# A change to a kernel

A Trainium2 kernel in Tile. Each change is traced through the code before it is run; then its result is given, and at the end why.

## The inputs

From the reference program:

~~~python
D_MODEL = 1024
BATCH = 1
SEQ = 256
DEPTH = 2
CHUNK = 64
Q_BLOCK = 128
N_HEADS = 4
HEAD_DIM = 128
BRANCH_W = N_HEADS * HEAD_DIM
RET_DK = HEAD_DIM
RET_DV = HEAD_DIM
GLA_DK = HEAD_DIM // 2
GLA_DV = HEAD_DIM
GLA_LOWRANK = 16
GLA_TAU = 16.0
FOX_D = HEAD_DIM
N_BRANCH = 3
D_FF = 2816
CONV_W = 3
ROPE_BASE = 10000.0
EPS = 1e-6
IN_SPLITS = (
    N_HEADS * RET_DK, N_HEADS * RET_DK, N_HEADS * RET_DV, N_HEADS * RET_DV,
    N_HEADS * GLA_DK, N_HEADS * GLA_DK, N_HEADS * GLA_DV, GLA_LOWRANK, N_HEADS * GLA_DV,
    N_HEADS * FOX_D, N_HEADS * FOX_D, N_HEADS * FOX_D, N_HEADS,
)
IN_W = sum(IN_SPLITS)
F32 = jnp.float32
DEPTH_2 = 4
N_MIXERS = 4
N_A = (DEPTH_2 + 3) // 4
N_B = (DEPTH_2 + 2) // 4
N_C = (DEPTH_2 + 1) // 4
N_D = DEPTH_2 // 4
A_HEADS = 4
A_DV = D_MODEL // A_HEADS
A_DK = A_DV // 2
A_CHUNK = 64
A_IN = 2 * A_HEADS * A_DK + 2 * A_HEADS * A_DV + 2 * A_HEADS
B_HEAD_DIM = 64
B_Q_HEADS = D_MODEL // B_HEAD_DIM
B_KV_HEADS = B_Q_HEADS // 8
def setup_inputs(seed=0):
    out = dict(first_inputs(seed))
    for name, value in second_inputs(seed + 1).items():
        if name != "x":
            out[name + "_2"] = value
    return out
def setup_inputs(seed=0):
    import zlib
    import numpy as np
    out = dict(_drawn_inputs(seed))
    spreads = {}
    factors = {'norm1_g': 5.105,
     'norm2_g': 5.948,
     'b_gla_a': 6.857,
     'b_fox_f': 7.097,
     'ret_norm_g': 8.0,
     'gla_norm_g': 8.0,
     'q_norm_g': 8.0,
     'k_norm_g': 8.0,
     'b_mg': 8.0,
     'b_conv': 8.0,
     'ada_b_2': 5.1,
     'mlstm_norm_2': 64.0,
     'swa_sinks_2': 8.0,
     'hgrn_lower_bounds_2': 5.799,
     'hgrn_norm_2': 8.0,
     'diff_norm_2': 87.958}
    for name, (base, spread) in spreads.items():
        noise = np.random.default_rng([zlib.crc32(name.encode()), seed]).standard_normal(out[name].shape)
        drawn = base * np.exp(spread * noise) if base else spread * noise
        out[name] = jnp.asarray(drawn.astype(out[name].dtype))
    for name, factor in factors.items():
        out[name] = (out[name] * factor).astype(out[name].dtype)
    return out
~~~

## The kernel

This version passes the check below. Parts that the changes do not touch are left out, as marked.

~~~python
import math
from contextlib import ExitStack
import numpy as np
import concourse.bass as bass
import concourse.tile as tile
from concourse import mybir
F32 = mybir.dt.float32
F32R = mybir.dt.float32r
BF16 = mybir.dt.bfloat16
I32 = mybir.dt.int32
AF = mybir.ActivationFunctionType
ALU = mybir.AluOpType
# ... lines 13 to 15 left out
S = 256
# ... lines 17 to 38 left out
def dense_specs():
    specs = []
    def add(name, kt, get, blocks):
        specs.append(dict(name=name, kt=kt, get=get, blocks=blocks))
    def tiles(name, kt, n, get, group=4):
# ... lines 44 to 55 left out
        for at, lo, n in pieces:
            out[:, at:at + n] = w[:, lo:lo + n]
        return out
    for l in range(2):
# ... lines 60 to 68 left out
        if l:
            for n, at in (("fq", FQ), ("fk", FK), ("fv", FV), ("gv", GV)):
# ... lines 71 to 115 left out
    at = 0
# ... lines 117 to 143 left out
def col_layout():
    names = []
    for l in range(2):
        names += [(f"n1{l}", 8), (f"n2{l}", 8), (f"ba{l}", 48), (f"rn{l}", 4), (f"gn{l}", 1),
                  (f"qn{l}", 1), (f"kn{l}", 1), (f"bmg{l}", 24), (f"cw{l}", 66), (f"cb{l}", 22),
                  (f"bf{l}", 1), (f"wa2{l}", 256)]
# ... lines 150 to 152 left out
    at, off = 0, {}
# ... lines 154 to 157 left out
def pack_cols(x):
# ... lines 159 to 163 left out
    for l in range(2):
        put(f"n1{l}", x["norm1_g"][l]); put(f"n2{l}", x["norm2_g"][l]); put(f"ba{l}", x["b_ada"][l])
        put(f"rn{l}", x["ret_norm_g"][l]); put(f"gn{l}", x["gla_norm_g"][l])
        put(f"qn{l}", x["q_norm_g"][l]); put(f"kn{l}", x["k_norm_g"][l])
# ... lines 168 to 170 left out
        out[:16, off[f"wa2{l}"]:off[f"wa2{l}"] + 256] = x["w_gla_a2"][l]
        out[16, off[f"wa2{l}"]:off[f"wa2{l}"] + 256] = x["b_gla_a"][l]
# ... lines 173 to 183 left out
def constants():
# ... lines 185 to 187 left out
    tabs["ident"] = np.eye(128)
# ... lines 189 to 195 left out
    same = (j // 64) == (i // 64)
    before = (j // 64) < (i // 64)
# ... lines 198 to 201 left out
        dd.append(np.concatenate([m[:128, :], m[128:, 128:]], 1))
    ret = np.concatenate(dd[:2] + [ret[0]] + dd[2:] + [ret[1]], 1).astype(np.float32)
    tabs["upper"] = np.where((p[:, None] > c[None, :]) & (p[:, None] // 64 == c[None, :] // 64), 1.0 / 16, 0.0)
    tabs["ind"] = np.where(p[:, None] // 64 == np.arange(2)[None, :], 1.0 / 16, 0.0)
    tabs["ntri"] = np.concatenate([np.where(p[:, None] <= c[None, :], -1.0, 0.0), np.full((128, 128), -1.0)], 1)
    s32, t32 = (p % 32)[:, None], np.arange(32)[None, :]
    lv = [s32 == t32]
    for L in (1, 2, 4, 8, 16):
        lv.append(((s32 // L) % 2 == 0) & (t32 // L == s32 // L + 1))
    tabs["hmask"] = np.concatenate([np.tile(m, (1, 2)) for m in lv], 1).astype(np.float64)
    inv8 = np.power(np.float32(500000.0), -np.arange(8, dtype=np.float32) * np.float32(2.0) / np.float32(16))
    tabs["inv8"] = np.broadcast_to(inv8[None, :], (128, 8))
    cm = np.where(c[None, :] > p[:, None], BIG, 0.0)
    masks = [np.eye(128), np.where(p[:, None] > c[None, :], BIG, 0.0), np.where(c[None, :] > p[:, None], 0.0, BIG), cm]
    tabs["masks"] = np.concatenate(masks, 1)
    off, at, out = {}, 0, []
    for n, v in tabs.items():
        off[n] = at
        at += v.shape[1]
        out.append(np.asarray(v, np.float32))
    return off, np.concatenate(out, 1), ret
class Kern:
    def __init__(self, ctx, tc, args, stop=None, tap=None):
        self.tc, self.nc, self.ctx = tc, tc.nc, ctx
        (self.x_d, self.c_d, self.pos_d, self.cols_d, self.const_d, self.ret_d, self.ada_d, self.w_d,
         self.out_d) = args
        self.stop = stop
        nc = self.nc
        self.co, ncols = col_layout()
        self.ko, kc, _ = constants()
        self.pc = ctx.enter_context(tc.tile_pool(name="pc", bufs=1))
        self.pw = ctx.enter_context(tc.tile_pool(name="pw", bufs=10))
        self.ph = ctx.enter_context(tc.tile_pool(name="ph", bufs=5))
# ... lines 235 to 241 stand in the diff
        self.si = 0
        self.bg = list(range(len(ADA_ORDER)))
        self.credit = 0.0
        self.fill = []
        self.loaded = []
        self.cols = self.pc.tile([128, ncols], F32, name="cols")
        nk = self.ko["masks"]
        self.const = self.pc.tile([128, nk], F32, name="const")
        self.masks = self.pc.tile([128, 512], BF16, name="masks")
        self.cb = self.pc.tile([128, D], F32, name="cb")
        self.X = [self.pc.tile([128, S], F32, name=f"X{f}") for f in range(8)]
        first = self.ko["upper"]
        self.silu_c(0)
        nc.scalar.dma_start(out=self.const[:, :first], in_=self.const_d[:, :first])
        self.posi = self.pc.tile([128, 2], I32, name="posi")
        nc.scalar.dma_start(out=self.cols[:, :self.co["rn0"]], in_=self.cols_d[:, :self.co["rn0"]])
        mf = self.t2()
        nc.scalar.dma_start(out=mf, in_=self.const_d[:, nk:nk + 512])
        nc.scalar.copy(self.masks, mf)
        for f in range(8):
            nc.scalar.dma_start(out=self.X[f], in_=self.x_d[:, f])
        nc.scalar.dma_start(out=self.posi, in_=self.pos_d)
        self.Z = [self.pc.tile([128, 2, 129], F32, name=f"Z{f}") for f in range(8)]
        for z in self.Z:
            nc.vector.memset(z[:, :, 128:129], 1.0)
        self.mod = [self.pc.tile([128, 48], F32, name=f"mod{l}") for l in range(6)]
        self.junk = self.pc.tile([128, D], BF16, name="junk")
    def silu_c(self, b):
        for lo in (0, 512):
            th, cv = self.t2(), self.t2()
            self.nc.sync.dma_start(out=cv, in_=self.c_d[b:b + 1, lo:lo + 512].to_broadcast([128, 512]))
            self.nc.scalar.activation(out=th, in_=cv, func=AF.Tanh, scale=0.5)
            self.nc.vector.scalar_tensor_tensor(out=self.cb[:, lo:lo + 512], in0=th, scalar=1.0, in1=cv,
                                                op0=ALU.add, op1=ALU.mult)
    def rest_of_inputs(self):
        nc = self.nc
        first, nk = self.ko["upper"], self.ko["masks"]
# ... lines 279 to 285 left out
    def k(self, name, n, lo=0):
        o = self.ko[name] + lo
        return self.const[:, o:o + n]
    def mask(self, name, n=128):
        o = {"ident": 0, "cmT": 128, "band": 256, "cm": 384}[name]
        return self.masks[:, o:o + n]
    def col(self, name, i=0, n=1):
        o = self.co[name] + i
        return self.cols[:, o:o + n]
# ... lines 295 to 299 left out
    def t1(self, shape=(128, S), dt=F32):
        return self.p1.tile(list(shape), dt, tag="t1", name="t1")
    def tt(self, shape):
        n = shape[1] if len(shape) == 2 else shape[1] * shape[2]
        if n >= 64:
            t = self.t1()[:, :n]
            return t if len(shape) == 2 else t.rearrange("p (a b) -> p a b", a=shape[1])
        return self.pt.tile(list(shape), F32, tag="n%d" % n, name="nr")
    def dps(self):
        return self.psd.tile([128, 512], F32, tag="d", name="dps")
    def mps(self):
        return self.psm.tile([128, 512], F32, tag="m", name="mps")
# ... lines 312 to 337 left out
    def modcols(self, l, g, add=0.0, f=0, n=8):
# ... lines 339 to 341 left out
        self.nc.vector.scalar_tensor_tensor(out=m, in0=m, scalar=add, in1=self.col(f"ba{l}", g * 8 + f, n),
# ... lines 343 to 350 left out
    def load_unit(self, lo):
# ... lines 352 to 359 left out
        for q in range(0, n, SPL):
            e = min(n, q + SPL)
            self.last = [
                nc.scalar.copy(h[:, q:e], raw[:, q:e]).ins,
                nc.vector.tensor_tensor(out=low[:, q:e], in0=raw[:, q:e], in1=h[:, q:e].bitcast(F32),
                                        op=ALU.subtract).ins]
        return (h, low)
    def blocks(self, n):
        pos = self.cpos
        u, r = divmod(pos, UNIT)
# ... lines 370 to 388 left out
        mm(pt, lhsT=h, rhs=x[:, 0], start=first, stop=False)
        mm(pt, lhsT=h, rhs=x[:, 1], start=False, stop=False)
        mm(pt, lhsT=low, rhs=x[:, 0], start=False, stop=last)
    def mm3n(self, pt, wb, x, sl, first, last):
        (h, low), mm = wb, self.nc.tensor.matmul
        mm(pt, lhsT=x[:, 0, sl], rhs=h, start=first, stop=False)
        mm(pt, lhsT=x[:, 0, sl], rhs=low, start=False, stop=False)
        mm(pt, lhsT=x[:, 1, sl], rhs=h, start=False, stop=last)
    def pinned(self):
        ctx = ExitStack()
        for ins in self.last:
            ctx.enter_context(self.tc.issue_after(ins))
        return ctx
    def step(self, n=1):
        for _ in range(n):
            if self.fill:
                self.fill.pop(0)()
    def drain(self):
        while self.fill:
            self.step()
    def dense_tile(self, xs, kt, pump):
        pt = self.dps()[:, :S]
        for kk in range(kt):
            self.mm3(pt, self.blocks(128), xs[kk], kk == 0, kk == kt - 1)
        self.pump(pump)
        return pt
    def dense_T(self, name, xs, evac, pump=0.5):
# ... lines 416 to 418 left out
        if group:
            ys = norm["y"] if norm else xs
            pts = [self.dps()[:, :ys[0].shape[2]] for _ in range(group)]
            for kk, f in group_order(kt, group):
                self.mm3(pts[f], self.blocks(128), ys[kk], kk == 0, kk == kt - 1)
                self.pump(pump / kt)
                if norm and (kk, f) == (kt - 3, group - 1):
# ... lines 426 to 442 left out
    def dense_N(self, name, xs, evac):
        s = self.begin(name)
        w, kt = s["width"], s["kt"]
        for c in range(s["n"]):
            bl = [self.blocks(w) for _ in range(kt)]
            for th in range(2):
                pt = self.dps()[:, :w]
                for kk in range(kt):
                    self.mm3n(pt, bl[kk], xs[kk], slice(th * 128, th * 128 + 128), kk == 0, kk == kt - 1)
                evac(c, th, pt)
                self.step(w // 256)
            self.pump(w / 170)
    def dense_together(self, name, x, evacs):
        s = self.begin(name)
        pts = []
        for i, (_, w) in enumerate(s["cs"]):
            pts.append([(self.dps() if i < 2 else self.mps())[:, :w] for _ in range(2)])
        xs, step = [], s["step"]
        for k0 in range(0, 8, step):
            xs += [x(k) for k in range(k0, k0 + step)]
            for (_, w), pp in zip(s["cs"], pts):
                for kk in range(k0, k0 + step):
                    wb = self.blocks(w)
                    for th in range(2):
                        self.mm3n(pp[th], wb, xs[kk], slice(th * 128, th * 128 + 128), kk == 0, kk == 7)
# ... lines 468 to 471 left out
    def rsqrt_n(self, v, n, out=None):
        e = self.nc.gpsimd
        y, t = self.tt([128, n]) if out is None else out, self.tt([128, n])
# ... lines 475 to 480 left out
        h = self.tt([128, n])
# ... lines 482 to 492 left out
    def stats(self, centred):
        w = 258 if centred else 256
        st = self.mps()[:, :w]
        self.nc.tensor.matmul(st, lhsT=self.mask("ident"), rhs=self.mask("cm", 1).to_broadcast([128, w]),
# ... lines 497 to 500 left out
        for th in range(2):
            self.nc.tensor.matmul(st[th], lhsT=z[:, th, 0:128], rhs=z[:, th], start=False, stop=(f == 7 and th == 1))
    def moments(self, st, centred, eps):
        nc = self.nc
        v, r = self.tt([128, 2]), self.tt([128, 4])
        for th in range(2):
            nc.vector.scalar_tensor_tensor(out=self.junk[:, 0:128], in0=st[th][:, 0:128], scalar=1.0 / D,
                                           in1=self.k("ident", 128), op0=ALU.mult, op1=ALU.mult,
                                           accum_out=v[:, th:th + 1])
        if centred:
            m, m2 = self.tt([128, 2]), self.tt([128, 2])
# ... lines 512 to 523 left out
    def spread(self, r, centred):
        nc = self.nc
        n = 4 if centred else 2
        bc = self.mps()[:, :n * 128]
        for i in range(n):
            nc.tensor.matmul(bc[:, i * 128:(i + 1) * 128], lhsT=r[:, i:i + 1].to_broadcast([128, 128]),
                             rhs=self.k("ident", 128), start=True, stop=True)
# ... lines 531 to 551 left out
    def fixer(self, rs, q):
        nc = self.nc
        def fix(pt):
            w, o = self.tt([128, 2]), self.t1()
# ... lines 556 to 562 left out
    def modulated(self, x, A, B, f, rs):
        nc = self.nc
        u = self.t1()
# ... lines 566 to 571 left out
    def transposed(self, src, n=2):
        pt = self.mps()[:, :S]
        for th in range(2):
            self.nc.tensor.transpose(pt[:, th * 128:(th + 1) * 128], src(th), self.k("ident", 128))
        return pt
    def head_stats(self, po, nh):
        nc = self.nc
        ss = self.tt([128, 2 * nh])
        w = po[0].shape[1] // nh
        for th in range(2):
# ... lines 582 to 590 left out
        for th in range(2):
# ... lines 592 to 598 left out
    def branch(self, on, nt, gcol, mul, at=None):
        nc, out = self.nc, []
        at = at or (lambda th, h: on[th][:, h * 128:(h + 1) * 128])
        for h in range(nt):
# ... lines 603 to 605 left out
            else:
                z = self.t1()
# ... lines 608 to 610 left out
    def silu(self, pt):
        t = self.t1()
# ... lines 613 to 616 left out
    def act(self, **kw):
        return self.nc.scalar.activation(**kw)
# ... lines 619 to 624 left out
    def log_sigmoid(self, out, z):
        nc = self.nc
        self.act(out=out, in_=z, func=AF.Abs)
        self.act(out=out, in_=out, func=AF.Exp, scale=-1.0)
        self.act(out=out, in_=out, func=AF.Ln, bias=1.0)
        return nc.vector.scalar_tensor_tensor(out=out, in0=z, scalar=0.0, in1=out, op0=ALU.min, op1=ALU.subtract)
    def rms_begin(self, l, g0, gname):
        A, B = self.modcols(l, g0 + 1, 1.0), self.modcols(l, g0)
        self.nc.vector.tensor_tensor(out=A, in0=A, in1=self.col(f"{gname}{l}", 0, 8), op=ALU.mult)
# ... lines 634 to 646 left out
    def hybrid(self, l, norm, last):
        nc = self.nc
        def rotated(name, xs):
            out, ab = [], {}
            def ev(f, pt):
                cs, sn = self.ret[0][:, 768:], self.ret[1][:, 768:]
                if f % 2 == 0:
                    a, b = self.t1(), self.t1()
# ... lines 655 to 657 left out
                else:
                    a, b = ab[0]
                    c, d = self.t1(), self.t1()
# ... lines 661 to 669 left out
        def evac_f(nm):
            def f(c, th, pt):
                t = self.t2()
                if nm not in fss:
                    fss[nm] = self.tt([128, 8])
# ... lines 675 to 686 left out
            return f
        def normed(nm, gcol):
            r = self.inv_rms(fss[nm], 8, 128, 1e-6)
            tT = [self.t2([128, 2, S]) for _ in range(2)]
            for th in range(2):
                t = fqk[nm, th]
                nc.vector.tensor_tensor(
                    out=t.rearrange("p (h w) -> p h w", h=4), in0=t.rearrange("p (h w) -> p h w", h=4),
                    in1=r[:, th * 4:(th + 1) * 4].unsqueeze(2).to_broadcast([128, 4, 128]), op=ALU.mult)
                pt = self.mps()
                for h in range(4):
                    nc.tensor.transpose(pt[:, h * 128:(h + 1) * 128], t[:, h * 128:(h + 1) * 128], self.k("ident", 128))
                for q in range(2):
                    self.act(out=tT[q][:, :, th * 128:(th + 1) * 128],
                                         in_=pt[:, q * 256:(q + 1) * 256].rearrange("p (h w) -> p h w", h=2),
                                         func=AF.Copy, scale=gcol)
            return tT
        def evac_to(out):
            def f(c, th, pt):
                t = self.t2()
                if th:
                    nc.vector.tensor_copy(t, pt)
                else:
                    nc.scalar.copy(t, pt)
                out.append(t)
            return f
        fv, gv = [], []
        evq, evk, evf, evg = evac_f("q"), evac_f("k"), evac_to(fv), evac_to(gv)
        if l == 0:
            hx = self.first_layer([lambda th, pt, e=e: e(0, th, pt) for e in (evq, evk, evf, evg)])
        else:
            rk, hx = rotated(f"rk{l}", norm)
        if l == 0:
# ... lines 720 to 728 stand in the diff
            nc.vector.memset(glr[0:32], 1.0)
            nc.scalar.copy(glr[0:16], pt[0:16])
            ins = self.act(out=ffr[32:36], in_=pt[32:36], func=AF.Identity, bias=self.col(f"bf{l}")[32:36]).ins
            with self.tc.issue_after(ins):
# ... lines 733 to 778 stand in the diff
            nc.tensor.matmul(sp, lhsT=lf[:, h:h + 1].to_broadcast([128, 128]),
                             rhs=self.k("ntri", 256)[:, 0:n], start=False, stop=False)
            if th:
                nc.tensor.matmul(sp[:, 128:256], lhsT=lf[:, 4 + h:5 + h].to_broadcast([128, 128]),
                                 rhs=self.k("ntri", 128), start=False, stop=False)
            nc.tensor.matmul(sp[:, n - 128:n], lhsT=self.mask("ident"), rhs=self.mask("cm"),
                             start=False, stop=True)
            nm = self.tt([128, 1])
            nc.vector.tensor_reduce(out=nm, in_=sp, axis=AX.X, op=ALU.max, negate=True)
            p = self.t1()
            self.act(out=p[:, :n], in_=sp, func=AF.Exp, bias=nm, accum_out=sums[:, th * 4 + h:th * 4 + h + 1])
            tp = self.mps()[:, :n]
            for j in range(th + 1):
                nc.tensor.transpose(tp[:, j * 128:(j + 1) * 128], p[:, j * 128:(j + 1) * 128], self.k("ident", 128))
            pT = self.t1()
            self.copy_to(pT[:, :n], tp)
            for j in range(th + 1):
                nc.tensor.matmul(pos[th][:, h * 128:(h + 1) * 128], lhsT=pT[:, j * 128:(j + 1) * 128],
                                 rhs=fv[j][:, h * 128:(h + 1) * 128], start=(j == 0), stop=(j == th))
        bf = []
        def fox_out():
# ... lines 800 to 812 stand in the diff
            t = self.t2()
            p4 = pt.rearrange("p (h w) -> p h w", h=4)
            nc.vector.tensor_reduce(out=m, in_=p4, axis=AX.X, op=ALU.add)
            nc.vector.tensor_scalar(out=m, in0=m, scalar1=1.0 / 128, scalar2=None, op0=ALU.mult)
            nc.vector.tensor_tensor(out=t.rearrange("p (h w) -> p h w", h=4), in0=p4,
                                    in1=m.unsqueeze(2).to_broadcast([128, 4, 128]), op=ALU.subtract)
            rv.append(t)
        self.dense_N(f"rv{l}", hx, evac_rv)
        if not l:
            rk, _ = rotated(f"rk{l}", hx)
        rq, _ = rotated(f"rq{l}", hx)
        def evac_gk(c, th, pt):
            nc.vector.tensor_tensor(out=kw[th], in0=pt, in1=kw[th], op=ALU.mult)
        self.dense_N(f"gk{l}", hx, evac_gk)
        self.drain()
        st = []
        def gla_state(p):
            kvp = [self.mps(), self.mps()]
            for n in range(4):
                c, a = n % 2, n // 2
                for s in range(2):
                    h = 2 * p + s
                    nc.tensor.matmul(kvp[c][s * 64:s * 64 + 64, a * 128:(a + 1) * 128],
                                     lhsT=kw[a][c * 64:c * 64 + 64, h * 64:h * 64 + 64],
                                     rhs=gv[a][c * 64:c * 64 + 64, h * 128:(h + 1) * 128], start=True, stop=True)
            t = self.t2()
            nc.vector.tensor_copy(t[:, 0:128], kvp[0][:, 0:128])
            for n in range(1, 4):
                nc.vector.scalar_tensor_tensor(out=t[:, n * 128:(n + 1) * 128], in0=t[:, (n - 1) * 128:n * 128],
                                               scalar=acol[:, p * 4 + n:p * 4 + n + 1],
                                               in1=kvp[n % 2][:, (n // 2) * 128:(n // 2 + 1) * 128],
                                               op0=ALU.mult, op1=ALU.add)
            st.append(t)
        gpos = []
        def gla_out(s):
            gpos.append(self.mps())
# ... lines 849 to 857 left out
        on = {}
        rpos = []
        def ret(h):
            if not rpos:
                rpos.extend([self.mps(), self.mps()])
# ... lines 863 to 878 left out
        self.fill = [lambda p=p: gla_state(p) for p in range(2)] + [lambda s=s: gla_out(s) for s in range(2)] + [
            lambda h=h: ret(h) for h in range(4)]
        self.fill.append(lambda: bg.extend(self.branch(on["g"], 4, lambda h: self.col(f"gn{l}"), sg, lambda th, h: on["g"][
            h % 2][:, (th * 2 + h // 2) * 128:(th * 2 + h // 2 + 1) * 128])))
        self.fill.append(lambda: br.extend(self.branch(on["r"], 4, lambda h: self.col(f"rn{l}", h), sr)))
        self.dense_T(f"gg{l}", hx, lambda f, pt: sg.append(self.silu(pt)))
# ... lines 885 to 887 left out
        self.dense_T(f"rg{l}", hx, lambda f, pt: sr.append(self.silu(pt)))
# ... lines 889 to 893 left out
        self.dense_T(f"mg{l}", hx, evac_mg)
# ... lines 895 to 898 left out
        for f in range(8):
            acc = None
            for n in range(3):
                pt = self.dense_tile(brs[n], 4, 0.25)
                i = f * 3 + n
                a = self.t1()
# ... lines 905 to 921 left out
        def evac_up(i, pt):
            f, second = divmod(i, 2)
            if not second:
                u = self.t1()
                self.act(out=u, in_=pt, func=AF.Identity, scale=self.col(f"cw{l}", 44 + f),
                                     bias=self.col(f"cb{l}", f))
                nc.vector.scalar_tensor_tensor(out=u[:, 1:], in0=pt[:, :S - 1], scalar=self.col(f"cw{l}", 22 + f),
                                               in1=u[:, 1:], op0=ALU.mult, op1=ALU.add)
                nc.vector.scalar_tensor_tensor(out=u[:, 2:], in0=pt[:, :S - 2], scalar=self.col(f"cw{l}", f),
# ... lines 931 to 947 left out
    def first_layer(self, evacs):
        nc = self.nc
        st = [self.mps()[:, :128] for _ in range(2)]
# ... lines 951 to 956 left out
        def x(f):
# ... lines 958 to 961 left out
            nc.vector.tensor_tensor(out=a, in0=a, in1=self.col("n10", f), op=ALU.mult)
# ... lines 963 to 966 left out
    def first_modulated(self, l):
# ... lines 968 to 970 left out
        for f in range(8):
            t = self.t2([128, 2, S], F32R)
            hf = self.t1()
# ... lines 974 to 980 left out
    def residual_norm(self, name, xs, i, s, nxt, defer=True):
# ... lines 982 to 984 left out
        lg, lb = self.col(f"lg{i}", s * 8, 8), self.col(f"lb{i}", s * 8, 8)
        if nxt:
            nl, ng = nxt
            A, B = self.modcols(nl, ng + 1, 1.0), self.modcols(nl, ng)
            c4 = self.pt.tile([128, 32], F32, tag="c4", name="c4", bufs=2)
# ... lines 990 to 1001 left out
        ns = self.t1()
        def two(ap):
            return ap.rearrange("p (a b) -> p a b", a=2)
        def evac(f, pt):
            nc.vector.scalar_tensor_tensor(out=z[f], in0=two(pt), scalar=G[:, f:f + 1], in1=two(self.X[f]),
                                           op0=ALU.mult, op1=ALU.add)
            if f == 0:
                sh = self.mps()[:, :S]
# ... lines 1010 to 1020 left out
        def tile(f, rs, q):
            normal(f, rs, q)
            t = self.t2([128, 2, S], F32R)
            u = self.t1()
# ... lines 1025 to 1042 left out
        hx = [t() for t in known()["after"]]
        for t in later:
            t()
        return hx
    def ffn(self, i, hx, nxt, defer):
# ... lines 1048 to 1057 left out
        self.dense_T(f"fi{i}", hx, evac, 0.4)
        return self.residual_norm(f"fo{i}", hid, i, 1, nxt, defer)
    def mlstm(self, hx):
        nc = self.nc
        ident = self.k("ident", 128)
        rows, lf, t0 = self.t1(), self.t1(), self.t1()
        nc.vector.memset(rows, 0.0)
        irow, F, G, one = self.t1(), self.t1(), self.t1(), self.t1()
        nc.vector.memset(one[0:4], 1.0)
        bg = self.col("bg")
        def evac_s(f, pt):
            self.act(out=irow[0:4], in_=pt[0:4], func=AF.Identity, bias=bg[0:4])
            self.act(out=t0[32:36], in_=pt[32:36], func=AF.Abs, bias=bg[32:36])
            self.act(out=t0[32:36], in_=t0[32:36], func=AF.Exp, scale=-1.0)
            self.act(out=t0[32:36], in_=t0[32:36], func=AF.Ln, bias=1.0)
            nc.vector.tensor_scalar(out=lf[32:36], in0=pt[32:36], scalar1=bg[32:36], scalar2=0.0,
                                    op0=ALU.add, op1=ALU.min)
            nc.vector.tensor_tensor(out=lf[0:4], in0=lf[32:36], in1=t0[32:36], op=ALU.subtract)
            nc.vector.tensor_tensor_scan(out=F[0:4], data0=one[0:4], data1=lf[0:4], initial=0.0,
# ... lines 1077 to 1080 left out
            nc.vector.tensor_tensor(out=lf[0:4], in0=F[0:4], in1=G[0:4], op=ALU.add)
            self.act(out=rows[32:36], in_=lf[0:4], func=AF.Exp, scale=-1.0)
            nc.vector.tensor_scalar(out=G[0:4], in0=G[0:4], scalar1=-1.0, scalar2=None, op0=ALU.mult)
        self.dense_T("ml_s", hx, evac_s)
        ac = self.pc.tile([128, 2, 36], F32, name="mlac")
        for th in range(2):
            pt = self.mps()[:, :36]
            nc.tensor.transpose(pt, rows[0:36, th * 128:(th + 1) * 128], ident[0:36, 0:36])
            nc.vector.tensor_copy(ac[:, th], pt)
        vn = [self.pv.tile([128, 4, 257], F32, tag="v", name="v") for _ in range(2)]
        for th in range(2):
# ... lines 1092 to 1094 left out
        self.dense_N("ml_v", hx, evac_v)
        E = []
        for h in range(4):
            e = self.t2([128, 384])
            ep = self.mps()[:, :384]
            nc.tensor.matmul(ep[:, 0:256], lhsT=ident[0:4, h:h + 1].to_broadcast([4, 128]), rhs=G[0:4], start=True, stop=False)
            nc.tensor.matmul(ep[:, 0:128], lhsT=self.mask("ident"), rhs=self.mask("cmT"), start=False, stop=True)
            nc.tensor.matmul(ep[:, 256:384], lhsT=ident[0:4, h:h + 1].to_broadcast([4, 128]), rhs=G[0:4, 128:256],
                             start=True, stop=False)
            nc.tensor.matmul(ep[:, 256:384], lhsT=self.mask("ident"), rhs=self.mask("cmT"), start=False, stop=True)
            self.act(out=e[:, 0:256], in_=ep[:, 0:256], func=AF.Exp, bias=ac[:, 0, h:h + 1])
            self.act(out=e[:, 256:384], in_=ep[:, 256:384], func=AF.Exp, bias=ac[:, 1, h:h + 1])
            E.append(e)
        qk = {}
        yn = [[None] * 4, [None] * 4]
        def head(h):
            q, kk = qk[2 * h], qk[2 * h + 1]
            sp = self.mps()[:, :384]
            nc.tensor.matmul(sp[:, 0:256], lhsT=kk[:, 0:128], rhs=q, start=True, stop=True)
            nc.tensor.matmul(sp[:, 256:384], lhsT=kk[:, 128:256], rhs=q[:, 128:256], start=True, stop=True)
            A = E[h]
            nc.vector.tensor_tensor(out=A, in0=sp, in1=A, op=ALU.mult)
            num = [self.mps()[:, :257], self.mps()[:, :257]]
# ... lines 1118 to 1120 left out
            den, ss = self.tt([128, 2]), self.tt([128, 2])
# ... lines 1122 to 1126 left out
            nc.vector.tensor_tensor(out=den, in0=den, in1=ac[:, :, 32 + h], op=ALU.max)
            r = self.tt([128, 2])
# ... lines 1129 to 1133 left out
            for th in range(2):
                t = self.t1()
                self.act(out=t, in_=num[th][:, 0:256], func=AF.Copy, scale=r[:, th:th + 1])
                yn[th][h] = t
        def evac_qk(f, pt):
            t = self.t1()
# ... lines 1140 to 1143 left out
            qk[f] = t
            if f % 2:
                head(f // 2)
        self.dense_T("ml_qk", hx, evac_qk)
        nw = self.mlnw
        ys = []
        def evac_o(f, pt):
            t = self.t1()
# ... lines 1152 to 1156 left out
        self.dense_T("ml_o", hx, evac_o)
# ... lines 1158 to 1163 left out
        for th in range(2):
# ... lines 1165 to 1186 left out
    def tables(self):
        nc = self.nc
        self.qg, self.hb = [], []
        for l in range(2):
            qg = self.pc.tile([128, 1], F32, name=f"qg{l}")
            nc.vector.tensor_scalar(out=qg, in0=self.col(f"qn{l}"), scalar1=128 ** -0.5, scalar2=None, op0=ALU.mult)
            hb = self.pc.tile([128, 24], F32, name=f"hb{l}")
            nc.vector.tensor_scalar(out=hb, in0=self.col(f"bmg{l}", 0, 24), scalar1=0.5, scalar2=None, op0=ALU.mult)
            self.qg.append(qg)
            self.hb.append(hb)
        self.nsink = self.pc.tile([128, 16], F32, name="nsink")
        nc.vector.tensor_scalar(out=self.nsink, in0=self.col("sink", 0, 16), scalar1=-1.0, scalar2=None, op0=ALU.mult)
        self.mlnw = self.pc.tile([128, 8], F32, name="mlnw")
        nc.vector.tensor_scalar(out=self.mlnw, in0=self.col("mn", 0, 8), scalar1=0.5, scalar2=None, op0=ALU.mult)
    def exp_tables(self):
        nc = self.nc
        hl = self.col("hlb", 0, 32).rearrange("p (r f) -> p r f", r=4)
        e = self.pc.tile([128, 4, 8], F32, name="hge")
        m, sm = self.pc.tile([128, 8], F32, name="hgm"), self.pc.tile([128, 8], F32, name="hgs")
        nc.vector.tensor_reduce(out=m, in_=hl.rearrange("p r f -> p f r"), axis=AX.X, op=ALU.max)
        nc.vector.tensor_tensor(out=e, in0=hl, in1=m.unsqueeze(1).to_broadcast([128, 4, 8]), op=ALU.subtract)
        self.act(out=e, in_=e, func=AF.Exp)
        nc.vector.tensor_reduce(out=sm, in_=e.rearrange("p r f -> p f r"), axis=AX.X, op=ALU.add)
        nc.vector.reciprocal(out=sm, in_=sm)
        nc.vector.tensor_tensor(out=m, in0=e[:, 1], in1=e[:, 2], op=ALU.add)
        nc.vector.tensor_tensor(out=m, in0=m, in1=sm, op=ALU.mult)
        ha = self.pc.tile([128, 8], F32, name="hga")
        na = self.pc.tile([128, 8], F32, name="hgna")
        la = self.pc.tile([128, 8], F32, name="hgla")
        nc.vector.tensor_scalar(out=na, in0=m, scalar1=0.5, scalar2=-0.5, op0=ALU.mult, op1=ALU.add)
        nc.vector.tensor_scalar(out=ha, in0=na, scalar1=-1.0, scalar2=None, op0=ALU.mult)
        nc.vector.tensor_tensor(out=la, in0=m, in1=ha, op=ALU.add)
        self.lower = ha, na, la
        lv = self.col("lam", 0, 256)
        lm = self.pc.tile([128, 4], F32, name="lm")
        nc.vector.scalar_tensor_tensor(out=self.junk[:, 0:64], in0=lv[:, 0:64], scalar=1.0, in1=lv[:, 64:128],
                                       op0=ALU.mult, op1=ALU.mult, accum_out=lm[:, 0:1])
        nc.vector.scalar_tensor_tensor(out=self.junk[:, 0:64], in0=lv[:, 128:192], scalar=1.0, in1=lv[:, 192:256],
                                       op0=ALU.mult, op1=ALU.mult, accum_out=lm[:, 1:2])
        self.act(out=lm[:, 0:2], in_=lm[:, 0:2], func=AF.Exp)
        nc.vector.tensor_tensor(out=lm[:, 2:3], in0=lm[:, 1:2], in1=lm[:, 0:1], op=ALU.subtract)
        nc.vector.tensor_scalar(out=lm[:, 2:3], in0=lm[:, 2:3], scalar1=-LAM_INIT, scalar2=None, op0=ALU.add)
        nc.vector.tensor_scalar(out=lm[:, 3:4], in0=self.col("dn"), scalar1=1.0 - LAM_INIT, scalar2=None, op0=ALU.mult)
        self.lam = lm
    def rope(self, dst, src, th, nh):
# ... lines 1232 to 1235 left out
        a, b = self.tt([128, nh, 8]), self.tt([128, nh, 8])
# ... lines 1237 to 1243 left out
    def swa(self, hx):
        nc = self.nc
        ident = self.k("ident", 128)
        vn, kn = [], []
        def evac_kv(th, pt):
            kt = self.t1()
# ... lines 1250 to 1252 left out
            kn.append(kt)
            v = self.tt([128, 128])
            nc.scalar.copy(v, pt[:, 128:256])
            vn.append(v)
        kT = []
        def keys():
            for g in range(2):
                t = self.t1()
                nc.scalar.copy(t, self.transposed(lambda th: kn[th][:, g * 128:(g + 1) * 128]))
                kT.append(t)
# ... lines 1263 to 1265 left out
        def group(c):
            qT = [self.t2([128, 2, S]), self.t2([128, 2, S])]
            for th in range(2):
                pt = self.mps()
                for p in range(4):
                    nc.tensor.transpose(pt[:, p * 128:(p + 1) * 128], qn[c, th][:, p * 128:(p + 1) * 128], ident)
                for x in range(2):
                    self.copy_to(qT[x][:, :, th * 128:(th + 1) * 128],
                                 pt[:, x * 256:(x + 1) * 256].rearrange("p (h w) -> p h w", h=2))
            pos = [self.mps(), self.mps()]
            sums, es = self.tt([128, 16]), self.tt([128, 16])
            for th in range(2):
                n = 128 * (th + 1)
                per = 512 // n
                for s in range(2):
                    rows = slice(s * 64, s * 64 + 64)
                    for p0 in range(0, 4, per):
# ... lines 1283 to 1285 left out
                        nc.tensor.matmul(s3, lhsT=self.mask("ident"), rhs=mask.unsqueeze(1).to_broadcast([128, per, n]),
                                         start=True, stop=False)
                        for x in range(per):
                            pr = p0 + x
                            nc.tensor.matmul(sp[:, x * n:(x + 1) * n],
                                             lhsT=qT[pr // 2][rows, pr % 2, th * 128:(th + 1) * 128],
                                             rhs=kT[c][rows, 0:n], start=False, stop=(x == per - 1))
                        nm = self.tt([128, per])
# ... lines 1294 to 1297 left out
                        nc.vector.tensor_tensor(out=es[:, o0:o0 + per], in0=nm,
                                                in1=self.col("sink", hh, per), op=ALU.add)
                        pp = self.t2()
                        for x in range(per):
                            self.act(out=pp[:, x * n:(x + 1) * n], in_=sp[:, x * n:(x + 1) * n],
                                                 func=AF.Exp, bias=nm[:, x:x + 1], scale=0.125,
                                                 accum_out=sums[:, o0 + x:o0 + x + 1])
                        tp = self.mps()
                        for x in range(4):
                            nc.tensor.transpose(tp[:, x * 128:(x + 1) * 128], pp[:, x * 128:(x + 1) * 128], ident)
                        pT = self.t2()
                        self.copy_to(pT, tp)
                        for x in range(per):
                            h = 2 * (p0 + x) + s
                            for j in range(th + 1):
                                nc.tensor.matmul(pos[th][:, h * 64:(h + 1) * 64],
                                                 lhsT=pT[:, x * n + j * 128:x * n + (j + 1) * 128],
                                                 rhs=vn[j][:, c * 64:(c + 1) * 64], start=(j == 0), stop=(j == th))
            self.act(out=es, in_=es, func=AF.Exp)
            nc.vector.tensor_tensor(out=sums, in0=sums, in1=es, op=ALU.add)
            r = self.tt([128, 16])
            nc.vector.reciprocal(out=r, in_=sums)
            on = []
            for th in range(2):
                t = self.t2()
                nc.vector.tensor_tensor(
                    out=t.rearrange("p (q s w) -> p q s w", q=4, s=2),
                    in0=pos[th].rearrange("p (q s w) -> p q s w", q=4, s=2),
# ... lines 1326 to 1328 left out
            out.extend(self.branch(on, 4, None, None))
# ... lines 1330 to 1337 left out
        self.dense_together("sw_kq", lambda k: hx[k], [evac_kv, lambda th, pt: evac_q(0, th, pt)])
        self.dense_N("sw_q", hx, lambda c, th, pt: evac_q(1, th, pt))
        return out
    def hgrn(self, norm):
        nc = self.nc
        ident = self.k("ident", 128)
        ha, na, la = self.lower
# ... lines 1345 to 1347 left out
        tiles = {}
        def pair_tiles(b):
            return dict(q=self.t2([128, 2, S]), qt=self.t2([128, 2, S]), k=self.t2([128, 2, S]),
                        f=self.t2([128, 2, S]), g=[self.mps(), self.mps()], pt=[None] * 2)
        store = []
        def evac(n, pt):
# ... lines 1354 to 1361 left out
            else:
# ... lines 1363 to 1366 left out
                nc.vector.tensor_scalar(out=f, in0=f, scalar1=ha[:, h:h + 1], scalar2=la[:, h:h + 1],
# ... lines 1368 to 1370 left out
        def levels(b):
            t = tiles.pop(b)
            q, qt, kk, f = t["q"], t["qt"], t["k"], t["f"]
            G = [self.mps()[:, :384], self.mps()[:, :384]]
            qf, kf, ff = (z.rearrange("p h w -> p (h w)") for z in (qt, kk, f))
            def small(lv, qs):
                for x in range(2):
                    for mm in range(8):
                        g, tl = mm % 4, mm // 4
                        nc.tensor.matmul(G[x][32 * g:32 * g + 32, lv * 64 + tl * 32:lv * 64 + tl * 32 + 32],
                                         lhsT=kk[:, x, 32 * mm:32 * mm + 32], rhs=qs[:, x, 32 * mm:32 * mm + 32],
# ... lines 1382 to 1388 left out
            while L < 128:
# ... lines 1390 to 1397 left out
                if L < 64:
                    new = self.tt([128, nb])
# ... lines 1400 to 1402 left out
                if L <= 16:
                    small({2: 2, 4: 3, 8: 4, 16: 5}[L], qt)
                    if L == 16:
                        low = []
                        for x in range(2):
                            g = self.t2([128, 384])
                            nc.vector.tensor_tensor(out=g, in0=G[x], in1=self.k("hmask", 384), op=ALU.mult)
                            d = self.tt([128, 64])
# ... lines 1411 to 1419 left out
                else:
                    for x in range(2):
                        at = AT[x]
                        if L == 32:
                            pp = self.mps()[:, :64]
                            for tl in range(2):
                                for s in range(2):
                                    a = tl * 128 + s * 64
                                    nc.tensor.matmul(pp[64 * s:64 * s + 32, tl * 32:tl * 32 + 32],
                                                     lhsT=kk[:, x, a:a + 32], rhs=qt[:, x, a + 32:a + 64],
# ... lines 1430 to 1435 left out
                        elif L == 64:
                            pp = self.mps()[:, :128]
                            for tl in range(2):
                                a = tl * 128
                                nc.tensor.matmul(pp[0:64, tl * 64:tl * 64 + 64], lhsT=kk[:, x, a:a + 64],
# ... lines 1441 to 1443 left out
                        else:
                            pp = self.mps()[:, :128]
                            nc.tensor.matmul(pp, lhsT=kk[:, x, 0:128], rhs=qt[:, x, 128:256], start=True, stop=True)
# ... lines 1447 to 1449 left out
        def heads(b):
            for x in range(2):
                h = 2 * b + x
                at = AT[x]
                if h % 4 == 0:
                    self.hpos = [self.mps(), self.mps()]
# ... lines 1456 to 1465 left out
        hx = self.dense_T("hg_qf0", norm, evac)
        self.dense_N("hg_v", hx, evac_v)
        heads(0)
        self.dense_T("hg_qf1", hx, lambda n, pt: evac(n + 4, pt))
        nw = self.col("hn", 0, 8)
        ys = []
        def evac_g(f, pt):
            sg = self.silu(pt)
            yt = self.transposed(lambda th: store[f // 4][th][:, (f % 4) * 128:(f % 4 + 1) * 128])
            z = self.t1()
            nc.vector.scalar_tensor_tensor(out=z, in0=yt, scalar=nw[:, f:f + 1], in1=sg, op0=ALU.mult, op1=ALU.mult)
            ys.append(self.split(z))
        self.dense_T("hg_g", hx, evac_g)
        return ys
    def diff(self, hx):
        nc = self.nc
        ident = self.k("ident", 128)
        lm = self.lam
        vn = [self.pv.tile([128, D], F32, tag="v", name="v") for _ in range(2)]
        kT = {}
        tmp = {}
        def to_T(src, c, dst):
            for th in range(2):
                pt = self.mps()
                for h in range(4):
                    nc.tensor.transpose(pt[:, h * 128:(h + 1) * 128], src[th][:, h * 128:(h + 1) * 128], ident)
# ... lines 1492 to 1502 left out
        self.dense_together("df_k", lambda k: hx[k], [lambda th, pt, c=c: roped(c, th, pt, kT) for c in range(2)])
        def evac_v(c, th, pt):
            nc.scalar.copy(vn[th][:, c * 512:(c + 1) * 512], pt)
        self.dense_N("df_v", hx, evac_v)
        qT, out = {}, []
        def group(c):
            pos = [self.mps(), self.mps()]
            for hp in range(2):
                q, kk = qT[c, hp], kT[c, hp]
                for th in range(2):
                    n = 128 * (th + 1)
                    sums = self.tt([128, 4])
                    pp = []
                    for x in range(2):
# ... lines 1517 to 1519 left out
                        for y in range(2):
                            nc.tensor.matmul(s3[:, y], lhsT=q[rows, y, th * 128:(th + 1) * 128],
                                             rhs=kk[rows, y, 0:n], start=True, stop=False)
                            nc.tensor.matmul(s3[:, y, n - 128:n], lhsT=self.mask("ident"), rhs=self.mask("cm"),
                                             start=False, stop=True)
                        nm = self.tt([128, 2])
# ... lines 1526 to 1528 left out
                        for y in range(2):
                            self.act(out=p_[:, y], in_=s3[:, y], func=AF.Exp, bias=nm[:, y:y + 1],
                                                 scale=0.125, accum_out=sums[:, x * 2 + y:x * 2 + y + 1])
                        pp.append(p_)
                    r = self.tt([128, 4])
                    nc.vector.reciprocal(out=r, in_=sums)
                    nc.vector.tensor_scalar(out=r[:, 2:4], in0=r[:, 2:4], scalar1=lm[:, 2:3], scalar2=None, op0=ALU.mult)
                    for y in range(2):
# ... lines 1537 to 1541 left out
                        tp = self.mps()[:, :n]
                        for j in range(th + 1):
                            nc.tensor.transpose(tp[:, j * 128:(j + 1) * 128], pp[0][:, y, j * 128:(j + 1) * 128], ident)
                        pT = self.t1()
                        self.copy_to(pT[:, :n], tp)
                        for j in range(th + 1):
                            nc.tensor.matmul(pos[th][:, h4 * 128:(h4 + 1) * 128], lhsT=pT[:, j * 128:(j + 1) * 128],
                                             rhs=vn[j][:, h * 128:(h + 1) * 128], start=(j == 0), stop=(j == th))
            on = self.scaled(pos, self.inv_rms(self.head_stats(pos, 4), 8, 128, 1e-6), 4)
            out.extend(self.branch(on, 4, lambda h: lm[:, 3:4], None))
        def evac_q(c, th, pt):
            roped(c, th, pt, qT)
            if th:
                group(c)
        self.dense_N("df_q", hx, evac_q)
        return out
    def run(self):
# ... lines 1559 to 1565 left out
        hx = self.first_modulated(2)
        for i, mixer in enumerate((self.mlstm, self.swa, self.hgrn, self.diff)):
            ys = mixer(hx)
            nxt = (2 + i, 3)
            last = stop == f"m{i}"
            hx = self.residual_norm(("ml_w", "sw_w", "hg_w", "df_w")[i], ys, i, 0, None if last else nxt)
# ... lines 1572 to 1574 left out
            hx = self.ffn(i, hx, None if last else (3 + i, 0), i == 1)
# ... lines 1576 to 1580 left out
def prepare(inputs):
    inputs = {k: np.asarray(v) for k, v in inputs.items()}
    return {
        "x": np.ascontiguousarray(inputs["x"].reshape(S, 8, 128).transpose(2, 1, 0)),
        "c": np.concatenate([inputs["c"].reshape(1, D), inputs["c_2"].reshape(1, D)], 0),
        "pos": np.ascontiguousarray(inputs["positions_2"].reshape(2, 128).T),
# ... lines 1587 to 1592 left out
def body(tc, args, stop=None):
    with ExitStack() as ctx:
        Kern(ctx, tc, args, stop).run()
# ... lines 1596 to 1609 left out
~~~

## The check

Each version is built for the chip and then run in the instruction-level simulator with its race detector on. The run must end, and the outputs must be finite and agree with the reference within bounds. A version can fail by a data race, a semaphore race, a deadlock, NaN or inf, wrong values, a read of memory that it has not written, or a refusal by the build. The simulator fills memory that was never written with NaN and refuses most reads of bytes that still belong to an earlier tile. Tile gives a tile its slot at its first write; tiles of one tag take their slots in the order in which the code first writes them, while other ready work may be reordered; a deadlock over slots is found when the kernel is built. The race detector takes semaphore waits and drains, with what follows from them, as order. Queue order serves between TensorE's matmuls and transposes, except in the row-tile case below; on another engine it does not order a compute instruction's write after an earlier compute instruction's read, whatever the distance. It also counts as data races, when nothing orders them, two engines on one PSUM bank and 32-partition quadrant, reads included; two matmuls from different row tiles of one tiling mode into one bank and quadrant; and two Pool instructions in which different Q7 cores both read or both write the same 16 partitions, the cores being counted from each operand's start partition. A wait on an engine's compute instruction covers its earlier compute instructions. Most reads of SBUF or PSUM bytes last written under another tensor's name are refused, padding included.

## Change 1, to the kernel above

~~~diff
--- before.py
+++ after.py
@@ -235,7 +235,7 @@
         self.p2 = ctx.enter_context(tc.tile_pool(name="p2", bufs=31))
         self.p1 = ctx.enter_context(tc.tile_pool(name="p1", bufs=10))
         self.pv = ctx.enter_context(tc.tile_pool(name="pv", bufs=2))
-        self.pt = ctx.enter_context(tc.tile_pool(name="pt", bufs=6))
+        self.pt = ctx.enter_context(tc.tile_pool(name="pt", bufs=10))
         self.psd = ctx.enter_context(tc.tile_pool(name="psd", bufs=4, space=PSUM))
         self.psm = ctx.enter_context(tc.tile_pool(name="psm", bufs=4, space=PSUM))
         self.specs, _ = dense_specs()
@@ -720,9 +720,11 @@
             with self.pinned():
                 self.tables()
         qg, hb = self.qg[l], self.hb[l]
-        if l == 0:
-            qT = normed("q", qg)
-            kT = normed("k", self.col(f"kn{l}"))
+        qk = {}
+        def norm_q():
+            qk["q"] = normed("q", qg)
+        def norm_k():
+            qk["k"] = normed("k", self.col(f"kn{l}"))
         glr = self.t1()
         ffr = self.t1()
         def evac_s(f, pt):
@@ -733,46 +735,49 @@
                 self.logs()
         self.dense_T(f"s{l}", hx, evac_s)
         la = []
-        zf = self.mps()[:, 0:8]
-        for th in range(2):
-            pz = self.mps()[:, :256]
-            nc.tensor.matmul(pz, lhsT=glr[0:17, th * 128:(th + 1) * 128],
-                             rhs=self.col(f"wa2{l}", 0, 256)[0:17], start=True, stop=True)
-            nc.tensor.transpose(zf[:, th * 4:th * 4 + 4], ffr[32:36, th * 128:(th + 1) * 128],
-                                self.k("ident", 4, 32)[32:36])
-            e = self.t1()
-            self.log_sigmoid(e, pz)
-            la.append(e)
-        lf = self.tt([128, 8])
-        ins = self.log_sigmoid(lf, zf).ins
-        if l == 0:
-            with self.tc.issue_after(ins):
-                self.exp_tables()
+        lf, acol = self.tt([128, 8]), self.tt([128, 8])
+        def logits():
+            zf = self.mps()[:, 0:8]
+            for th in range(2):
+                pz = self.mps()[:, :256]
+                nc.tensor.matmul(pz, lhsT=glr[0:17, th * 128:(th + 1) * 128],
+                                 rhs=self.col(f"wa2{l}", 0, 256)[0:17], start=True, stop=True)
+                nc.tensor.transpose(zf[:, th * 4:th * 4 + 4], ffr[32:36, th * 128:(th + 1) * 128],
+                                    self.k("ident", 4, 32)[32:36])
+                e = self.t1()
+                self.log_sigmoid(e, pz)
+                la.append(e)
+            ins = self.log_sigmoid(lf, zf).ins
+            if l == 0:
+                with self.tc.issue_after(ins):
+                    self.exp_tables()
         kw = []
-        ac = self.mps()[:, :8]
-        for p in range(2):
+        def decays():
+            ac = self.mps()[:, :8]
+            for p in range(2):
+                for th in range(2):
+                    nc.tensor.matmul(ac[:, p * 4 + th * 2:p * 4 + th * 2 + 2], lhsT=la[th][:, p * 128:(p + 1) * 128],
+                                     rhs=self.k("ind", 2), start=True, stop=True)
+            self.act(out=acol, in_=ac, func=AF.Exp)
             for th in range(2):
-                nc.tensor.matmul(ac[:, p * 4 + th * 2:p * 4 + th * 2 + 2], lhsT=la[th][:, p * 128:(p + 1) * 128],
-                                 rhs=self.k("ind", 2), start=True, stop=True)
-        acol = self.tt([128, 8])
-        self.act(out=acol, in_=ac, func=AF.Exp)
-        for th in range(2):
-            rc = self.mps()[:, :256]
-            nc.tensor.matmul(rc, lhsT=self.k("upper", 128), rhs=la[th][:, 0:256], start=True, stop=True)
-            w = self.t1()
-            self.act(out=w, in_=rc, func=AF.Exp)
-            kw.append(w)
+                rc = self.mps()[:, :256]
+                nc.tensor.matmul(rc, lhsT=self.k("upper", 128), rhs=la[th][:, 0:256], start=True, stop=True)
+                w = self.t1()
+                self.act(out=w, in_=rc, func=AF.Exp)
+                kw.append(w)
         if l:
+            self.fill = [logits, decays]
             self.dense_N(f"fq{l}", hx, evq)
-            qT = normed("q", qg)
+            self.fill += [norm_q]
             self.dense_N(f"fk{l}", hx, evk)
-            kT = normed("k", self.col(f"kn{l}"))
+            self.fill += [norm_k]
             self.dense_N(f"fv{l}", hx, evf)
-            self.dense_N(f"gv{l}", hx, evg)
-        pos = [self.mps(), self.mps()]
+        pos = []
         sums = self.tt([128, 8])
         def fox(h, th):
-            q, kk = qT[h // 2][:, h % 2], kT[h // 2][:, h % 2]
+            if not pos:
+                pos.extend([self.mps(), self.mps()])
+            q, kk = (qk[i][h // 2][:, h % 2] for i in "qk")
             n = 128 * (th + 1)
             sp = self.dps()[:, :n]
             nc.tensor.matmul(sp, lhsT=q[:, th * 128:(th + 1) * 128], rhs=kk[:, 0:n], start=True, stop=False)
@@ -800,13 +805,18 @@
             r = self.tt([128, 8])
             nc.vector.reciprocal(out=r, in_=sums)
             bf.extend(self.branch(self.scaled(pos, r, 4), 4, None, None))
-        self.fill = [lambda h=h, th=th: fox(h, th) for h in range(4) for th in range(2)] + [fox_out]
+        fill = [lambda h=h, th=th: fox(h, th) for h in range(4) for th in range(2)] + [fox_out]
+        if l:
+            self.fill += fill
+            self.dense_N(f"gv{l}", hx, evg)
         gq = []
         def evac_gq(f, pt):
             t = self.t1()
             nc.scalar.mul(t, pt, 64 ** -0.5)
             gq.append(t)
         self.dense_T(f"gq{l}", hx, evac_gq)
+        if not l:
+            self.fill = [norm_q, norm_k, logits, decays] + fill
         rv = []
         def evac_rv(c, th, pt):
             m = self.tt([128, 4])
~~~

### Trace

1. The hunks in order.
 - `pt` pool: `bufs` goes from 6 to 10 for every small tag `n1`, `n2`, `n4`, `n8` and so on.
 - Hunk 2: `normed("q")` and `normed("k")` become `norm_q` and `norm_k`, which store into the dict `qk`.
 - Hunk 3: the gate work becomes `logits` (tiles `glr`, `ffr`, `zf`, `pz`, `e`, `lf`) and `decays` (`ac`, `acol`, `rc`, `kw`). For l=1 they are filled into `fq`, the norms into `fk` and `fv`. `pos` is made by the first `fox`.
 - Hunk 4: the fox list starts in `gv` for l=1. For l=0, `[norm_q, norm_k, logits, decays] + fill` starts after `gq`.

2. When does each filler run at l=1? `dense_N` calls `self.step(w // 256)` after each `evac`. The widths agree with 512: `fox` reads `fv[j][:, h*128...]` for four heads, and `evac_f` keeps 8 statistics. So two steps follow each th.
 - fq: th=0 runs `evq`, then `logits` and `decays`; th=1 runs `evq`, and the list is empty.
 - fk: th=0 runs `evk`, then `norm_q`.
 - fv: th=0 runs `evf`, then `norm_k`.
 - gv: th=0 runs fox(0,0) and fox(0,1); th=1 runs fox(1,0) and fox(1,1).
 - Whatever is left goes to `gq` and later, and at the latest to `self.drain()` after `gk`.

3. Does `norm_q` read `fss["q"]` before both halves exist? It is appended only after `dense_N(f"fq{l}")` returns, when both `evq` calls are in the code. `norm_k` is likewise appended after fk. The first fox is appended after fv, so `fv[0]`, `fv[1]`, `qk["q"]` and `qk["k"]` are all there. If a step count were smaller than taken, the list order would still put `norm_k` before any fox.

4. At l=0, `first_layer` writes q, k, f and g before all this, so the norms have their input. The list is set after `gq`. In `rv`, `evac_rv` views the tile as four heads of 128, so w=512. Th=0 steps `norm_q` and `norm_k`; th=1 steps `logits` and `decays`. Does `evac_gk` need `kw[th]` earlier? `dense_N(f"gk{l}")` comes after rv, rk and rq, so `kw` has two entries. `lf` is written in `logits`, before any fox in the list. `acol` is read in `gla_state`, which is listed only after the drain.

5. Python names. `q, kk = (qk[i][h // 2][:, h % 2] for i in "qk")` yields two views, and `h` and `qk` are closed over. `pos` is a list extended in place, so fox and `fox_out` share it. `la` and `kw` are appended to, not rebound. `lf` and `acol` are made in the outer scope and are the same tiles inside. The `ins` in `logits` is local and is used there by `issue_after`. At l=0 `exp_tables` sets `self.lower` and `self.lam`, which `hgrn` and `diff` read much later.

6. Does `self.fill = [logits, decays]` at l=1 throw away entries of layer 0? The layer-0 list ends with `bg.extend` and `br.extend`; `dense_tile(brs[n], 4, 0.25)` needs their results before the layer can finish. Entries added in lines 905 to 921 and 931 to 947 would not be visible. The old code also replaced the list in this layer, only later, and no printed line outside this function's lists appends to it.

7. Slots of `n8`. Each tile takes its slot at first write, so `lf`, `acol` and `sums` made early hold nothing yet. l=0 order: fss q and k, the `inv_rms` temporaries of q (y, t, h and perhaps one more), the same for k, lf, acol, sums. The long holders are fss q, fss k, lf, acol, sums: five, two of which end at the norms. l=1: fss q, lf, acol, fss k, then norm temporaries, at most four holders plus about four temporaries, within 10. With the former 6 this would have been near or over. Here the larger pool closes it.

8. Slots of `t1`, 10 in all. At l=0, `glr` and `ffr` now live through `gq`, which adds two tiles (4 × 64 columns). At logits there are `glr`, `ffr`, two `gq` and two `e`: six. At decays `glr` and `ffr` have had their last reader; two `gq`, two `e` and two `w` make six. In rk: two `gq`, two `kw`, `a`, `b`, `c`, `d`, and a fox's `p` and `pT`: ten at most, if all overlapped. Code order lets `p` and `pT` end before `c` and `d` are needed. The outputs of `rotated` stand in left-out lines; that fox work can meet `rotated` is not shown to be new, since the old list had nine entries against four rv steps. At l=1, `evq` prints only `t2` and small tiles, so `glr` and `ffr` are light.

9. Slots of `p2`, 31. At l=0 the four `fqk` tiles live on to the norms: hx 8, fqk 4, fv 2, gv 2, rv 1, `tT` 2 to 4, about 21 before other background use. That leaves room on the printed lines.

10. PSUM. `psm` has 4 banks. In `logits` the order of first writes is pz0, zf, pz1: three. `normed` holds one at a time, up to two overlapping. `decays` holds `ac`, then two `rc`. `pos` is taken only by the first fox, after all of these, so two held banks plus `tp` make three. The first write of `pos` in fox therefore avoids holding banks across logits. `psd`: fox takes `sp` after the th's `evac` has read its bank, so in gv no accumulation is open across it. Inside `dense_T` the place of the step is left out.

11. Two groups in one bank? `zf` is written by two transposes into columns 0:4 and 4:8; both overwrite, and the PSUM page of the Trainium skill says the clearing of bits leaves data alone. `ac` has one-shot matmuls in separate columns. The fox chains per head are finished before the next head starts. The moved blocks keep these orders internally.

12. Unwritten reads: `glr[0:17]` is covered by memset `glr[0:32]` and the copy; `ffr[32:36]` by the Identity activation. `s{l}` runs before either is filled. Engine operands are unchanged: VectorE and ScalarE read PSUM, and no GpSimd operand is added. Ordering between engines is Tile's.

13. Space: four more slots per small tag, with tiles of at most 63 floats and mostly 16 or fewer, is some 1 to 3 KiB per partition. The total cannot be formed because pools `pw` and `ph` are left out.

14. Weighing. No certain fault was found. Possible ones are a slot deadlock in rk at l=0 (t1 or dps, with unseen lines) and the small SBUF growth. The riskiest new access is `evac_gk` reading `kw[th]` at l=0, closed by the four rv steps that run `logits` and `decays` before gk. The forecast is a pass.

Verdict before the run: it passes the check (chance of passing: 80 in 100).

### Result

The version passed the check.

## Why change 1 passed

A near version deadlocked:

~~~text
DeadlockException: Deadlock detected!
Tile v_11982 (needed by I-11984, InstMemset from kernel.py::1102) is waiting for a slot of tag 'v' (without tag= or offset=, a tile's tag is its name) of pool 'pv' (bufs=2); all of that tag's slots are held by v_552, v_554.
Tile nr_6549 (needed by I-6552, InstTensorScalarPtr from kernel.py::480) is waiting for a slot of tag 'n8' of pool 'pt' (bufs=6); all of that tag's slots are held by nr_6356, nr_6357, nr_6408, nr_6539, nr_6546, nr_6547.
[cut]
~~~

From that version to this one:

~~~diff
--- before.py
+++ after.py
@@ -236,5 +236,5 @@
         self.p1 = ctx.enter_context(tc.tile_pool(name="p1", bufs=10))
         self.pv = ctx.enter_context(tc.tile_pool(name="pv", bufs=2))
-        self.pt = ctx.enter_context(tc.tile_pool(name="pt", bufs=6))
+        self.pt = ctx.enter_context(tc.tile_pool(name="pt", bufs=10))
         self.psd = ctx.enter_context(tc.tile_pool(name="psd", bufs=4, space=PSUM))
         self.psm = ctx.enter_context(tc.tile_pool(name="psm", bufs=4, space=PSUM))
~~~

The riskiest place is tag `n8` in the second layer. There `lf, acol = self.tt([128, 8]), self.tt([128, 8])` are written by `logits` and `decays` during `fq`, and stay held: `lf` until `fox`, `acol` until `gla_state`. `norm_q` now runs inside `fk`, after `evk` has opened `fss["k"]`. So `lf`, `acol`, both `fss` tiles and the temporaries of `rsqrt_n` are wanted together.

The near version had `bufs=6`. Its message shows six holders and a seventh tile, `nr_6549`, wanted at a left-out line of `rsqrt_n`. Likely the adjacent `nr_6356` and `nr_6357` are `lf` and `acol`, `nr_6408` and `nr_6539` the two `fss` tiles, and `nr_6546` and `nr_6547` the pair `y, t`; the message does not name them. `lf` is freed only by `fox`, which needs `norm_q`: a cycle. The wait for `v_11982` is likely a consequence.

The rule, from the check and the message: a tile takes its slot at first write, and waits when all slots are held by tiles whose readers come later. `bufs=10` on `pt` leaves room. The original kernel passed with six, likely because in this layer `qT = normed("q", qg)` came before `evk`, so `fss["k"]` was not yet held.

On a chip. No chip run of this version is shown, and a pass in the simulator leaves that open.

The trace in hindsight. The forecast was right. Step 7 decided it: it counted `lf`, `acol` and both `fss` tiles as holders beside the temporaries and said six slots "would have been near or over". The message shows six held and a seventh wanted.

Step 13 is false in "pools `pw` and `ph` are left out": their lines are printed with `bufs=10` and `bufs=5`; what is missing is the lines that make their tiles, with the shapes and tags.

Step 7's "about four temporaries" was a guess, since lines of `rsqrt_n` are left out; at least three follow if the likely naming holds. Steps 6, 8 and 9 rested on left-out lines.

The pass settles the doubts over `t1`, `dps`, the replaced `fill` list and SBUF space for this build.

To carry over. When work is deferred past the first write of another tile of the same tag, recount that tag's holders at the new place, including long-lived tiles whose readers depend on the deferred work, and compare with `bufs`.
